# A change to a kernel

A Trainium2 kernel in Tile for eight cores. Each change is traced through the code before it is run; then its result is given, and at the end why.

## The inputs

From the reference program:

~~~python
D_MODEL = 1024
BATCH = 1
SEQ = 1024
DEPTH = 1
CHUNK = 64
N_ATTN_HEADS = 8
HEAD_DIM = 64
ATTN_WIDTH = N_ATTN_HEADS * HEAD_DIM
CONV_GROUPS = 8
CONV_WIDTH_CH = 512
CONV_K = 3
Q_BLOCK = 128
FFN_HIDDEN = int(math.ceil(8 * D_MODEL / 3 / 256) * 256)
RMS_EPS = 1e-6
_COLS = [ATTN_WIDTH, ATTN_WIDTH, ATTN_WIDTH, N_ATTN_HEADS,
         CONV_WIDTH_CH, CONV_WIDTH_CH, CONV_WIDTH_CH,
         D_MODEL, D_MODEL]
IN_COLS = sum(_COLS)
_SPLITS = list(np.cumsum(_COLS)[:-1])
kernel_name = "hybrid_shortconv_fox_sandwich_block"
_drawn_inputs = setup_float32
def setup_float32(seed: int = 0) -> dict:
    key = jax.random.key(0)
    ks = jax.random.split(key, 12)
    f32 = jnp.float32
    def nrm(k, shape, fan_in):
        return jax.random.normal(k, shape, f32) * (fan_in ** -0.5)
    def gain(k):
        return 1.0 + 0.05 * jax.random.normal(k, (DEPTH, D_MODEL), f32)
    return {
        "x": jax.random.normal(ks[0], (BATCH, SEQ, D_MODEL), f32),
        "norm_mix_pre": gain(ks[1]),
        "norm_mix_post": gain(ks[2]),
        "w_in": nrm(ks[3], (DEPTH, D_MODEL, IN_COLS), D_MODEL),
        "b_f": 2.0 + 0.5 * jax.random.normal(ks[4], (DEPTH, N_ATTN_HEADS), f32),
        "conv_w": nrm(ks[5], (DEPTH, CONV_K, CONV_WIDTH_CH), CONV_K),
        "w_branch": nrm(ks[6], (DEPTH, 2, ATTN_WIDTH, D_MODEL), ATTN_WIDTH),
        "w_out": nrm(ks[7], (DEPTH, D_MODEL, D_MODEL), D_MODEL),
        "norm_ffn_pre": gain(ks[8]),
        "norm_ffn_post": gain(ks[9]),
        "w_gate_up": nrm(ks[10], (DEPTH, D_MODEL, 2 * FFN_HIDDEN), D_MODEL),
        "w_down": nrm(ks[11], (DEPTH, FFN_HIDDEN, D_MODEL), FFN_HIDDEN),
    }
def setup_float32(seed=0):
    import zlib
    import numpy as np
    out = dict(_drawn_inputs(seed))
    spreads = {}
    factors = {}
    for name, (base, spread) in spreads.items():
        noise = np.random.default_rng([zlib.crc32(name.encode()), seed]).standard_normal(out[name].shape)
        drawn = base * np.exp(spread * noise) if base else spread * noise
        out[name] = __import__('jax').numpy.asarray(drawn.astype(out[name].dtype))
    for name, factor in factors.items():
        out[name] = (out[name] * factor).astype(out[name].dtype)
    return out
def setup_inputs():
    return {k: jnp.asarray(v).astype(jnp.bfloat16) for k, v in setup_float32(0).items()}
~~~

## The kernel

This version passes the check below.

~~~python
from contextlib import ExitStack
import numpy as np
import ml_dtypes
import concourse.bass as bass
from concourse import mybir
from concourse.libnrt import (
    PhysicalAddress,
    get_dma_mask_from_physical,
    logical_to_physical_core_id,
)
BF = mybir.dt.bfloat16
F32 = mybir.dt.float32
AF = mybir.ActivationFunctionType
OP = mybir.AluOpType
AX = mybir.AxisListType
EPS = 1e-6
GROUPS = [list(range(8))]
def input_shard_spec():
    return {
        "b_f": (None, ("core_a", "core_b", "hbm")),
        "conv_w": (None, None, ("core_a", "core_b")),
    }
def _consts():
    t = np.zeros((128, 128 * 3 + 24), np.float32)
    i = np.arange(128)
    t[:, 0:128] = np.eye(128)
    t[:, 128:256] = np.where(i[None, :] <= i[:, None], 0.0, -1e30)
    t[:, 256:384] = i[:, None] <= i[None, :]
    for b in range(8):
        for s in range(3):
            t[32 * s + b, 384 + 3 * b + s] = 1.0
    return t.astype(ml_dtypes.bfloat16)
def _parity():
    return np.array([[1 - r % 2, r % 2] for r in range(8)], np.float32).astype(ml_dtypes.bfloat16)
def kernel(tc, ins, outs):
    nc = tc.nc
    out = outs[0]
    x_d = ins["x"][0]
    w_in = ins["w_in"][0]
    def kview(ap):
        return ap.rearrange("(k p) n -> p k n", p=128)
    with (
        tc.sbuf_pool(name="const", bufs=1) as cp,
        tc.sbuf_pool(name="big", bufs=1) as bp,
        tc.sbuf_pool(name="work", bufs=1) as sb,
        tc.sbuf_pool(name="rot", bufs=2) as rot,
        tc.psum_pool(name="psA", bufs=2) as psA,
        tc.psum_pool(name="psB", bufs=4) as psB,
        ExitStack() as stack,
    ):
        def big(kb, shape, dt, name):
            return bp.tile(shape, dt, name=name, offset=int(kb * 1024))
        w_b = big(88, [128, 2, 4, 1024], BF, "w_b")
        ctab = nc.inline_tensor(_consts(), name="ctab")
        cst = cp.tile([128, 408], BF, name="cst")
        g1r = cp.tile([8, 128], BF, name="g1r")
        nc.scalar.dma_start(out=cst[:], in_=ctab[:, :])
        nc.scalar.dma_start(out=w_b[:, 1, 0:1, 0:768], in_=kview(ins["w_branch"][0, 1, 0:128, 0:768]))
        nc.scalar.preload_act_table_set("natural_log_exp_and_others")
        pid = nc.partition_id()
        par = pid % 2
        wt = big(50, [128, 512], BF, "wt")
        nc.vector.memset(wt[:], 0.0)
        ptab = nc.inline_tensor(_parity(), name="ptab")
        ident = cst[:, 0:128]
        cmask = cst[:, 128:256]
        sel = cst[0:96, 384:408].rearrange("p (b s) -> p b s", s=3)
        w_vf = big(152.25, [128, 8, 65], BF, "w_vf")
        w_qk = big(153.5, [128, 8, 128], BF, "w_qk")
        w_cv = big(155.5, [128, 3, 8, 128], BF, "w_cv")
        w_g = big(161.5, [128, 8, 256], BF, "w_g")
        x_own = big(120, [128, 1024], BF, "x_own")
        bf_b = cp.tile([128, 1], BF, name="bf_b")
        pm_b = cp.tile([128, 2], BF, name="pm_b")
        gst = cp.tile([27, 128], BF, name="gst")
        nc.sync.dma_start(
            out=x_own[:], in_=x_d.rearrange("(h r) f -> h r f", h=2)[:, bass.ds(pid * 64, 64), :]
        )
        nc.sync.dma_start(out=w_qk[:, :, 0:64], in_=kview(w_in[:, bass.ds(pid * 64, 64)]))
        nc.sync.dma_start(out=w_qk[:, :, 64:128], in_=kview(w_in[:, bass.ds(pid * 64 + 512, 64)]))
        nc.sync.dma_start(out=w_vf[:, :, 0:64], in_=kview(w_in[:, bass.ds(pid * 64 + 1024, 64)]))
        nc.sync.dma_start(out=w_vf[:, :, 64:65], in_=kview(w_in[:, bass.ds(pid + 1536, 1)]))
        nc.sync.dma_start(
            out=w_g[:, 0:5], in_=kview(w_in[0:640, bass.ds(pid * 256 + 3080, 256)])
        )
        nc.gpsimd.dma_start(out=g1r[:], in_=ins["norm_mix_pre"][0].rearrange("(k p) -> k p", p=128))
        nc.gpsimd.dma_start(
            out=pm_b[:], in_=ptab[bass.ds(pid, 1), :].rearrange("a b -> (a b)").partition_broadcast(128)
        )
        nc.gpsimd.dma_start(out=bf_b[:], in_=ins["b_f"][0].partition_broadcast(128))
        hs = [big(122 + h, [128, 8, 64], BF, f"hs{h}") for h in range(2)]
        def load_rest():
            nc.vector.tensor_copy(out=w_g[:, 5, 0:1], in_=hs[1][:, 7, 63:64])
            nc.sync.dma_start(
                out=w_g[:, 5:8], in_=kview(w_in[640:1024, bass.ds(pid * 256 + 3080, 256)])
            )
            for j in (1, 2, 0):
                nc.sync.dma_start(
                    out=w_cv[:, j],
                    in_=kview(w_in[:, bass.ds((pid - par) * 64 + 1544 + 512 * j, 128)]),
                )
            for j, nm in enumerate(("norm_mix_post", "norm_ffn_pre")):
                nc.sync.dma_start(
                    out=gst[8 * j : 8 * j + 8, :], in_=ins[nm][0].rearrange("(k p) -> k p", p=128)
                )
            nc.sync.dma_start(out=gst[16:19, :], in_=ins["conv_w"][0])
            nc.sync.dma_start(
                out=gst[19:27, :], in_=ins["norm_ffn_post"][0].rearrange("(k p) -> k p", p=128)
            )
            nc.sync.dma_start(
                out=w_b[:, 1, 0:1, 768:1024], in_=kview(ins["w_branch"][0, 1, 0:128, 768:1024])
            )
            nc.sync.dma_start(out=w_b[:, 1, 1:4], in_=kview(ins["w_branch"][0, 1, 128:512]))
            nc.sync.dma_start(out=w_b[:, 0], in_=kview(ins["w_branch"][0, 0]))
            for j in range(2):
                nc.sync.dma_start(
                    out=w_o[:, 4 * j : 4 * j + 4], in_=kview(ins["w_out"][0, 512 * j : 512 * j + 512])
                )
        w_o = big(104, [128, 8, 1024], BF, "w_o")
        wgu = ins["w_gate_up"][0]
        wdn = ins["w_down"][0]
        w_gu = {}
        def load_gu(g, j, mark=None, k0=0, k1=8):
            if j == 0 and k0 == 0:
                w_gu[g] = big(8 * g, [128, 2, 8, 256], BF, f"w_gu{g}")
            if mark is not None:
                nc.vector.tensor_copy(out=w_gu[g][0 : mark.shape[0], j, k0, 0:1], in_=mark)
            c = 2816 * j + g * 256
            nc.sync.dma_start(
                out=w_gu[g][:, j, k0:k1], in_=kview(wgu[128 * k0 : 128 * k1, c : c + 256])
            )
        g1f = cp.tile([128, 8], F32, name="g1f")
        eps1 = cp.tile([128, 1], F32, name="eps1")
        nc.vector.memset(eps1[:], EPS)
        ut = cp.tile([128, 128], F32, name="ut")
        nc.gpsimd.tensor_copy(out=ut[:], in_=cst[:, 256:384])
        ones_f = cp.tile([128, 128], F32, name="ones_f")
        nc.gpsimd.memset(ones_f[:], 1.0)
        ones_b = cp.tile([128, 128], BF, name="ones_b")
        nc.gpsimd.memset(ones_b[:], 1.0)
        hT = big(136, [128, 2, 8, 512], BF, "hT")
        q_aug = big(72.5, [67, 1024], BF, "q_aug")
        k_aug = big(74.5, [67, 1024], BF, "k_aug")
        nc.gpsimd.memset(q_aug[64:67, :], 1.0)
        v_sb = big(76.5, [128, 8, 64], BF, "v_sb")
        f_sb = sb.tile([128, 8], F32, name="f_sb")
        junk = big(44, [128, 1024], BF, "junk")
        def rstd_of(ss, name, n=1, bias=None):
            lnv = rot.tile([128, n], F32, name=name + "l", tag=f"lnv{n}")
            nc.scalar.activation(
                lnv[:], ss, AF.Ln, bias=eps1[:] if bias is None else bias, scale=1.0 / 1024
            )
            r = rot.tile([128, n], F32, name=name, tag=f"rstd{n}")
            nc.scalar.activation(r[:], lnv[:], AF.Exp, scale=-0.5)
            return r
        pmf = cp.tile([128, 2], F32, name="pmf")
        bff = cp.tile([128, 1], F32, name="bff")
        rcv = sb.tile([128, 8, 192], BF, name="rcv")
        rcv1 = sb.tile([128, 8, 128], BF, name="rcv1")
        ybr = [sb.tile([64, 8, 64], BF, name=f"ybr{h}") for h in range(2)]
        ET = mybir.EngineType
        order = ExitStack()
        order.enter_context(
            tc.manual_schedule(engines={ET.PE, ET.Pool, ET.SP, ET.Activation, ET.DVE})
        )
        exch = ExitStack()
        cc = exch.enter_context(
            tc.collective(
                replica_groups=GROUPS,
                shared_outs=[hT[:], rcv[:], ybr[0][:], rcv1[:], ybr[1][:]],
                sems=8,
            )
        )
        def send(k, dst, src):
            n = cc.remote_dma_broadcast_einops(
                dst[:], src[:], remote_sem=cc.sems[k], rearrange="R p S f -> S p R f"
            )
            return lambda: cc.wait_inc(cc.sems[k], n, acquire=[dst[:]])
        def send_h(h, q):
            ks = slice(4 * q, 4 * q + 4)
            n = cc.remote_dma_broadcast_einops(
                hT[:, h, ks].rearrange("p k (r f) -> p k r f", f=64), hs[h][:, ks],
                remote_sem=cc.sems[4 + 2 * h + q], repeat="R p k f -> S p k R f",
            )
            return lambda: cc.wait_inc(cc.sems[4 + 2 * h + q], n, acquire=[hT[:, h, ks]])
        def warm(n, w=512):
            p = psB.tile([128, 512], F32, name="warm", tag="B")
            for _ in range(n):
                nc.tensor.matmul(p[:, 0:w], lhsT=wt[:, 0:128], rhs=wt[:, 0:w], start=True, stop=True)
        cs_ = [sb.tile([96, 128], BF, name=f"cs{c}") for c in range(2)]
        for c in range(2):
            nc.gpsimd.memset(cs_[c][:], 0.0)
        ss0 = sb.tile([128, 1], F32, name="ss0")
        ss1 = sb.tile([128, 1], F32, name="ss1")
        nc.scalar.activation(junk[:, 0:512], x_own[:, 0:512], AF.Square, accum_out=ss0[:])
        nc.vector.tensor_tensor_reduce(
            out=junk[:, 512:1024], in0=x_own[:, 512:1024], in1=x_own[:, 512:1024],
            scale=1.0 / 1024, scalar=EPS, op0=OP.mult, op1=OP.add, accum_out=ss1[:],
        )
        r0 = rstd_of(ss0[:], "r0", bias=ss1[:])
        warm(11)
        pg1 = psB.tile([128, 8], F32, name="pg1", tag="B")
        nc.tensor.matmul(pg1[:], lhsT=g1r[:], rhs=ident[0:8, 0:8], start=True, stop=True)
        dr = big(52, [128, 128], BF, "dr")
        nc.vector.tensor_scalar(dr[:], ident, r0[:], None, OP.mult)
        nc.vector.tensor_copy(out=g1f[:], in_=pg1[:])
        ptr = []
        for q in range(2):
            ptr.append(psA.tile([128, 4, 128], F32, name=f"ptr{q}", tag="A"))
            for k in range(4):
                kk = 4 * q + k
                nc.tensor.matmul(
                    ptr[q][:, k], lhsT=x_own[:, kk * 128 : (kk + 1) * 128], rhs=dr[:],
                    start=True, stop=True,
                )
        ptx = psB.tile([128, 8, 128], BF, name="ptx", tag="B")
        for k in range(8):
            nc.tensor.transpose(ptx[:, k], x_own[:, k * 128 : (k + 1) * 128], ident)
        xT = sb.tile([128, 8, 128], BF, name="xT")
        nc.scalar.copy(out=xT[:], in_=ptx[:])
        wh = []
        for h in range(2):
            for q in range(2):
                ks = slice(4 * q, 4 * q + 4)
                nc.vector.tensor_tensor(
                    out=hs[h][:, ks], in0=ptr[q][:, :, 64 * h : 64 * h + 64],
                    in1=g1f[:, ks].unsqueeze(2).to_broadcast([128, 4, 64]), op=OP.mult,
                )
                wh.append(send_h(h, q))
        warm(9)
        wh[0]()
        nc.gpsimd.tensor_copy(out=pmf[:], in_=pm_b[:])
        nc.gpsimd.tensor_copy(out=bff[:], in_=bf_b[:])
        for w in wh[1:]:
            w()
        load_rest()
        order.close()
        stack.enter_context(tc.manual_schedule(engines={ET.PE, ET.Pool, ET.SP}))
        def h_rows(c, k):
            return hT[:, c, k, :]
        def h_block(b, k):
            return hT[:, b // 4, k, 128 * (b % 4) : 128 * (b % 4) + 128]
        pvf = {}
        def vf(b):
            if b % 4 == 0:
                pvf[b // 4] = psB.tile([128, 4, 65], F32, name="pvf", tag="B")
            p = pvf[b // 4]
            for k in range(8):
                nc.tensor.matmul(
                    p[:, b % 4], lhsT=h_block(b, k), rhs=w_vf[:, k, :],
                    start=(k == 0), stop=(k == 7),
                )
        def f_out(c):
            nc.scalar.activation(
                f_sb[:, 4 * c : 4 * c + 4].unsqueeze(2), pvf[c][:, :, 64:65], AF.Identity, bias=bff[:]
            )
        def v_out(c):
            nc.vector.tensor_copy(out=v_sb[:, 4 * c : 4 * c + 4, :], in_=pvf[c][:, :, 0:64])
        pqk = {}
        def qk(c, k0=0, k1=8):
            if k0 == 0:
                pqk[c] = psB.tile([128, 512], F32, name="pqk", tag="B")
            for k in range(k0, k1):
                nc.tensor.matmul(
                    pqk[c][:], lhsT=w_qk[:, k, :], rhs=h_rows(c, k),
                    start=(k == 0), stop=(k == 7),
                )
        def qk_out(c):
            p = pqk[c]
            nc.scalar.mul(out=q_aug[0:64, c * 512 : (c + 1) * 512], in_=p[0:64, :], mul=0.125)
            nc.vector.tensor_copy(out=k_aug[0:64, c * 512 : (c + 1) * 512], in_=p[64:128, :])
        fn = sb.tile([128, 8], F32, name="fn")
        finc = sb.tile([128, 8], F32, name="finc")
        fpre = sb.tile([128, 8], F32, name="fpre")
        def forget_a(c):
            cl = slice(4 * c, 4 * c + 4)
            a = sb.tile([128, 4], F32, name=f"fa{c}")
            nc.scalar.activation(a[:], f_sb[:, cl], AF.Abs)
            e = sb.tile([128, 4], F32, name=f"fe{c}")
            nc.scalar.activation(e[:], a[:], AF.Exp, scale=-1.0)
            l = sb.tile([128, 4], F32, name=f"fl{c}")
            nc.scalar.activation(l[:], e[:], AF.Ln, bias=1.0)
            nc.vector.scalar_tensor_tensor(
                fn[:, cl], f_sb[:, cl], 0.0, l[:], OP.min, OP.subtract, reverse1=True
            )
            m = 4 * c + 4
            nc.vector.tensor_tensor_scan(finc[:, 0:m], ones_f[:, 0:m], fn[:, 0:m], 0.0, OP.mult, OP.add)
            nc.vector.tensor_tensor(out=fpre[:, cl], in0=finc[:, cl], in1=fn[:, cl], op=OP.subtract)
        def forget_p(c):
            cl = slice(4 * c, 4 * c + 4)
            pc = psB.tile([4, 128], F32, name="pc", tag="B")
            nc.tensor.matmul(pc[:], lhsT=fn[:, cl], rhs=ut[:], start=True, stop=False)
            nc.tensor.matmul(pc[:], lhsT=fpre[:, cl], rhs=ones_f[:], start=False, stop=True)
            return pc
        def forget_d(c, pc):
            cs = cs_[c]
            nc.vector.tensor_copy(out=cs[0:4, :], in_=pc[:])
            r1 = sb.tile([4, 128], F32, name=f"cr1{c}")
            nc.vector.tensor_tensor(out=r1[:], in0=pc[:], in1=cs[0:4, :], op=OP.subtract)
            nc.vector.tensor_copy(out=cs[32:36, :], in_=r1[:])
            mid = sb.tile([4, 128], BF, name=f"cmid{c}")
            nc.vector.tensor_copy(out=mid[:], in_=r1[:])
            nc.vector.tensor_tensor(out=cs[64:68, :], in0=r1[:], in1=mid[:], op=OP.subtract)
        def forget_c(c):
            pk = psB.tile([3, 512], F32, name="pk", tag="B")
            for b in range(4):
                nc.tensor.matmul(
                    pk[:, b * 128 : (b + 1) * 128], lhsT=sel[:, b, :], rhs=cs_[c][:],
                    start=True, stop=True,
                )
            nc.vector.tensor_copy(out=k_aug[64:67, c * 512 : (c + 1) * 512], in_=pk[:])
        snd = sb.tile([128, 8, 192], BF, name="snd")
        snd1 = sb.tile([128, 8, 128], BF, name="snd1")
        z = big(54, [128, 514], BF, "z")
        gc = big(56.25, [128, 514], F32, "gc")
        gb_sb = big(58.5, [128, 512], F32, "gb_sb")
        dw = [big(60.5 + 0.25 * t, [128, 128], BF, f"dw{t}") for t in range(3)]
        pcv = {}
        def conv_mm(j, k0=0, k1=8):
            if k0 == 0:
                pcv[j] = psB.tile([128, 512], F32, name=f"pcv{j}", tag="B")
            p = pcv[j]
            for k in range(k0, k1):
                nc.tensor.matmul(
                    p[:], lhsT=w_cv[:, j, k, :], rhs=hT[:, bass.ds(par, 1), k, :],
                    start=(k == 0), stop=(k == 7),
                )
            if k1 < 8:
                return
            if j == 2:
                ph = psB.tile([128, 2, 2], F32, name="ph", tag="B")
                for jj in (1, 2):
                    for k in range(8):
                        nc.tensor.matmul(
                            ph[:, jj - 1], lhsT=w_cv[:, jj, k, :], rhs=hT[:, 0, k, 510:512],
                            start=(k == 0), stop=(k == 7),
                        )
            if j == 1:
                nc.scalar.copy(out=gc[:, 2:514], in_=p[:])
            elif j == 2:
                nc.vector.tensor_tensor(out=z[:, 2:514], in0=p[:], in1=gc[:, 2:514], op=OP.mult)
                nc.scalar.copy(out=gc[:, 0:2], in_=ph[:, 0])
                nc.vector.scalar_tensor_tensor(
                    z[:, 0:2], ph[:, 1], pmf[:, 1:2], gc[:, 0:2], OP.mult, OP.mult
                )
            else:
                nc.scalar.copy(out=gb_sb[:], in_=p[:])
        turn = [0]
        def sigmoid(p, shape, at):
            i = turn[0] = turn[0] + 1
            e = big(at + 2 * (i % 2), [128, *shape], F32, f"sge{i}")
            nc.scalar.activation(e[:], p, AF.Exp, scale=-1.0)
            l = big(at + 4 + 2 * (i % 2), [128, *shape], F32, f"sgl{i}")
            nc.scalar.activation(l[:], e[:], AF.Ln, bias=1.0)
            return l
        pgt = {}
        def gate(m, h, k0=0, k1=8):
            if k0 == 0:
                pgt[m, h] = psB.tile([128, 8, 64], F32, name="pgt", tag="B")
            p = pgt[m, h]
            for k in range(k0, k1):
                nc.tensor.matmul(
                    p[:], lhsT=w_g[:, k, 128 * m : 128 * m + 128], rhs=h_rows(h, k),
                    start=(k == 0), stop=(k == 7),
                )
        def gate_in(m, h):
            return sigmoid(pgt[m, h][:], (8, 64), 62.5)
        def gate_fin(m, h, l):
            o = 64 * m
            nc.scalar.activation((snd1 if h else snd)[:, :, o : o + 64], l[:], AF.Exp, scale=-1.0)
        def gate_out(m, h):
            gate_fin(m, h, gate_in(m, h))
        ybs = [sb.tile([64, 8, 64], BF, name=f"ybs{h}") for h in range(2)]
        p_sb, pT, ris, sps, rss, nms = {}, {}, {}, {}, {}, {}
        def att_s(i, mx=True):
            L = (i + 1) * 128
            s_ps = sps[i] = psA.tile([128, 1024], F32, name="s_ps", tag="A")
            for c0 in range(0, L, 512):
                c1 = min(L, c0 + 512)
                last = c1 == L
                nc.tensor.matmul(
                    s_ps[:, c0:c1], lhsT=q_aug[:, i * 128 : (i + 1) * 128], rhs=k_aug[:, c0:c1],
                    start=True, stop=not last,
                )
                if last:
                    nc.tensor.matmul(
                        s_ps[:, L - 128 : L], lhsT=ident, rhs=cmask, start=False, stop=True
                    )
            if mx:
                att_m(i)
        def att_m(i):
            L = (i + 1) * 128
            nms[i] = rot.tile([128, 1], F32, name="nm")
            nc.vector.tensor_reduce(nms[i][:], sps[i][:, 0:L], AX.X, OP.max, negate=True)
        def att_e(i):
            L = (i + 1) * 128
            p_sb[i] = big(46 + 2 * (i % 2), [128, 1024], BF, f"p_sb{i}")
            rss[i] = rot.tile([128, 1], F32, name="rs")
            nc.scalar.activation(
                p_sb[i][:, 0:L], sps[i][:, 0:L], AF.Exp, bias=nms[i][:], accum_out=rss[i][:]
            )
        def att_n(i):
            ris[i] = rot.tile([128, 1], F32, name="ri")
            nc.vector.reciprocal(ris[i][:], rss[i][:])
        pts = {}
        def att_t(i, evac=True):
            pT[i] = big(50 + 2 * (i % 2), [128, 8, 128], BF, f"pT{i}")
            for c0 in range(0, i + 1, 4):
                c1 = min(i + 1, c0 + 4)
                pt = pts[i, c0] = psB.tile([128, 4, 128], F32, name="pt", tag="B")
                for j in range(c0, c1):
                    nc.tensor.matmul(
                        pt[:, j - c0], lhsT=p_sb[i][:, j * 128 : (j + 1) * 128], rhs=ident,
                        start=True, stop=True,
                    )
                if evac:
                    att_c(i, c0, i % 2 if i < 4 else c0 == 0)
        def att_c(i, c0, on_act):
            c1 = min(i + 1, c0 + 4)
            eng = nc.scalar.copy if on_act else nc.vector.tensor_copy
            eng(out=pT[i][:, c0:c1], in_=pts[i, c0][:, 0 : c1 - c0])
        pos = {}
        def att_v(i, evac=True):
            po = pos[i] = psB.tile([128, 64], F32, name="po", tag="B")
            for j in range(i + 1):
                nc.tensor.matmul(
                    po[:], lhsT=pT[i][:, j], rhs=v_sb[:, j, :], start=(j == 0), stop=(j == i)
                )
            if evac:
                att_o(i)
        def att_o(i):
            for t in range(2):
                ps = slice(64 * t, 64 * t + 64)
                nc.vector.tensor_scalar(
                    ybs[i // 4][:, 2 * (i % 4) + t, :], pos[i][ps, :], ris[i][ps, :], None, OP.mult
                )
        x2T = sb.tile([128, 8, 128], BF, name="x2T")
        h2T = sb.tile([128, 8, 128], BF, name="h2T")
        def bc_rows(t):
            return t.unsqueeze(2).to_broadcast([128, 8, 64])
        def bc_chunks(t):
            return t.unsqueeze(1).to_broadcast([128, 8, 64])
        ysum = {}
        def heads_t(h):
            ysum[h] = rot.tile([128, 4, 64], BF, name="ys")
            p = psB.tile([128, 4, 64], F32, name="pyt", tag="B")
            for j in range(4):
                nc.tensor.matmul(
                    p[:, j], lhsT=ybr[h][:, 2 * j : 2 * j + 2, :].rearrange("p s f -> p (s f)"),
                    rhs=ident[0:64, 0:64], start=True, stop=True,
                )
            return p
        def branch(h, i):
            p = psA.tile([128, 8, 64], F32, name=f"pab{i}", tag="A")
            for c in range(8):
                for j in range(4):
                    nc.tensor.matmul(
                        p[:, c], lhsT=w_b[:, i, j, c * 128 : (c + 1) * 128],
                        rhs=ysum[h][:, j] if i else rcv[:, 2 * j + h, 128:192],
                        start=(j == 0), stop=(j == 3),
                    )
            return p
        def branch_b(h):
            if h:
                return [None, branch(h, 1)]
            pab = psA.tile([128, 2, 8, 64], F32, name="pab", tag="A")
            for c in range(8):
                for j in range(4):
                    nc.tensor.matmul(
                        pab[:, 1, c], lhsT=w_b[:, 1, j, c * 128 : (c + 1) * 128],
                        rhs=ysum[h][:, j], start=(j == 0), stop=(j == 3),
                    )
            return pab
        def branch_a(h, pab):
            if h:
                pab[0] = branch(h, 0)
                return
            for c in range(8):
                for j in range(4):
                    nc.tensor.matmul(
                        pab[:, 0, c], lhsT=w_b[:, 0, j, c * 128 : (c + 1) * 128],
                        rhs=rcv[:, 2 * j + h, 128:192], start=(j == 0), stop=(j == 3),
                    )
        def merge(h, pab, between=None):
            g = (rcv1 if h else rcv)[:, :, 0:128].rearrange("p (j c) (m f) -> p j c m f", j=2, m=2)
            def fold(t):
                return t.rearrange("p (c m) f -> p c m f", m=2)
            m1 = mtmp[2 * h]
            m2 = mtmp[2 * h + 1]
            nc.vector.tensor_tensor(out=fold(m2[:]), in0=g[:, 1], in1=fold(pab[1][:] if h else pab[:, 1]), op=OP.mult)
            if between is not None:
                between()
            nc.vector.tensor_tensor(out=fold(m1[:]), in0=g[:, 0], in1=fold(pab[0][:] if h else pab[:, 0]), op=OP.mult)
            mg = rot.tile([128, 8, 64], BF, name="mg")
            nc.vector.tensor_tensor(out=mg[:], in0=m1[:], in1=m2[:], op=OP.add)
            return mg
        def wout(h, mg):
            pm = psA.tile([128, 8, 64], F32, name="pm", tag="A")
            for c in range(8):
                for k in range(8):
                    nc.tensor.matmul(
                        pm[:, c], lhsT=w_o[:, k, c * 128 : (c + 1) * 128], rhs=mg[:, k],
                        start=(k == 0), stop=(k == 7),
                    )
            return pm
        def wout_t(pm):
            t = rot.tile([128, 8, 64], F32, name="tch", tag="tch", bufs=2)
            nc.vector.tensor_tensor(out=t[:], in0=pm[:], in1=bc_rows(gvf[:, 0]), op=OP.mult)
            return t
        def square(src):
            sq = rot.tile([128, 8, 64], BF, name="sq")
            nc.scalar.activation(sq[:], src, AF.Square)
            return sq
        def colsum(sq):
            ps = psA.tile([128, 64], F32, name="pss", tag="A")
            for c in range(8):
                nc.tensor.matmul(ps[:], lhsT=ones_b[:], rhs=sq[:, c], start=(c == 0), stop=(c == 7))
            return ps
        def chain1b(h, r, t, between=None):
            hs = slice(64 * h, 64 * h + 64)
            u = rot.tile([128, 8, 64], F32, name="uch", bufs=1)
            nc.vector.tensor_tensor(out=u[:], in0=t[:], in1=bc_chunks(r[:]), op=OP.mult)
            nc.vector.tensor_tensor(out=x2T[:, :, hs], in0=u[:], in1=xT[:, :, hs], op=OP.add)
            if between is not None:
                between()
            return square(x2T[:, :, hs])
        def chain1b_split(r, t):
            ua = rot.tile([128, 8, 64], F32, name="uch", bufs=1)
            sq = rot.tile([128, 8, 64], BF, name="sq")
            def bc(n_):
                return r[:].unsqueeze(1).to_broadcast([128, n_, 64])
            PARTS = ((0, 3, nc.vector), (3, 3, nc.vector), (6, 2, nc.gpsimd))
            for k, n_, eng in PARTS:
                eng.tensor_tensor(out=ua[:, k : k + n_], in0=t[:, k : k + n_], in1=bc(n_), op=OP.mult)
            for k, n_, eng in PARTS:
                eng.tensor_tensor(
                    out=x2T[:, k : k + n_, 0:64], in0=ua[:, k : k + n_], in1=xT[:, k : k + n_, 0:64],
                    op=OP.add,
                )
            for k, n_, eng in PARTS[0:2]:
                nc.scalar.activation(sq[:, k : k + n_], x2T[:, k : k + n_, 0:64], AF.Square)
            nc.vector.tensor_tensor(
                out=sq[:, 6:8], in0=x2T[:, 6:8, 0:64], in1=x2T[:, 6:8, 0:64], op=OP.mult
            )
            return sq
        def chain2_split(t2, r2):
            for k, n_, eng in ((6, 2, nc.gpsimd), (0, 3, nc.vector), (3, 3, nc.vector)):
                eng.tensor_tensor(
                    out=h2T[:, k : k + n_, 0:64], in0=t2[:, k : k + n_],
                    in1=r2[:].unsqueeze(1).to_broadcast([128, n_, 64]), op=OP.mult,
                )
        def chain1t(h):
            hs = slice(64 * h, 64 * h + 64)
            t2 = rot.tile([128, 8, 64], F32, name="t2ch", tag="tch", bufs=2)
            nc.vector.tensor_tensor(out=t2[:], in0=x2T[:, :, hs], in1=bc_rows(gvf[:, 1]), op=OP.mult)
            return t2
        def chain2(h, t2, r2):
            hs = slice(64 * h, 64 * h + 64)
            nc.vector.tensor_tensor(out=h2T[:, :, hs], in0=t2[:], in1=bc_chunks(r2[:]), op=OP.mult)
        gsb = cp.tile([128, 27], F32, name="gsb")
        gvf = gsb[:, 0:16].rearrange("p (j k) -> p j k", j=2)
        cwf = gsb[:, 16:19]
        g4f = gsb[:, 19:27]
        mtmp = {}
        RA = slice(0, 64)
        RB = slice(64, 128)
        qk(0)
        for b in range(4):
            vf(b)
        f_out(0)
        forget_a(0)
        qk(1)
        forget_d(0, forget_p(0))
        for b in range(4, 8):
            vf(b)
        qk_out(0)
        v_out(0)
        f_out(1)
        forget_a(1)
        gate(0, 0)
        forget_c(0)
        gate_out(0, 0)
        qk_out(1)
        v_out(1)
        gate(1, 0, 0, 4)
        stack.enter_context(tc.manual_schedule(engines={ET.Activation, ET.DVE}))
        att_s(0)
        att_e(0)
        gate(1, 0, 4, 8)
        att_n(0)
        att_s(1)
        att_t(0)
        att_e(1)
        gate_out(1, 0)
        pc = forget_p(1)
        conv_mm(1, 0, 4)
        att_n(1)
        att_v(0)
        att_s(2)
        att_t(1)
        att_e(2)
        forget_d(1, pc)
        conv_mm(1, 4, 8)
        pgs = psB.tile([128, 27], F32, name="pgs", tag="B")
        nc.tensor.matmul(pgs[:], lhsT=gst[:], rhs=ident[0:27, 0:27], start=True, stop=True)
        att_n(2)
        nc.vector.tensor_copy(out=gsb[:], in_=pgs[:])
        for t in range(3):
            nc.gpsimd.tensor_scalar(dw[t][:], ident, cwf[:, t : t + 1], None, OP.mult)
        att_v(1)
        att_s(3)
        att_t(2, False)
        att_c(2, 0, True)
        att_e(3)
        forget_c(1)
        conv_mm(2, 0, 5)
        att_n(3)
        load_gu(0, 0, rss[3][:])
        att_v(2)
        att_t(3)
        conv_mm(2, 5, 8)
        att_v(3)
        w1 = send(1, ybr[0], ybs[0])
        load_gu(0, 1, ybs[0][:, 7, 63:64])
        load_gu(1, 0, k1=2)
        w1()
        att_s(4)
        att_e(4)
        conv_mm(0)
        att_n(4)
        pcc = psB.tile([128, 8, 64], F32, name="pcc", tag="B")
        for t in range(3):
            nc.tensor.matmul(pcc[:], lhsT=dw[t][:], rhs=z[:, t : t + 512], start=(t == 0), stop=(t == 2))
        nc.vector.tensor_tensor(
            out=snd[:, :, 128:192], in0=pcc[:],
            in1=gb_sb[:].rearrange("p (s f) -> p s f", f=64), op=OP.mult,
        )
        w0 = send(0, rcv, snd)
        for k in range(4):
            mtmp[k] = big(153.5 + 2 * k, [128, 8, 64], F32, f"mt{k}")
        load_gu(1, 0, snd[:, 7, 191:192], k0=2)
        for g, j in ((1, 1), (2, 0), (2, 1), (3, 0), (3, 1), (4, 0), (4, 1)):
            load_gu(g, j)
        att_s(5, False)
        gate(0, 1, 0, 2)
        pyt = heads_t(0)
        nc.scalar.copy(out=ysum[0][:], in_=pyt[:])
        att_t(4, False)
        att_c(4, 0, True)
        att_m(5)
        att_c(4, 4, False)
        att_e(5)
        gate(0, 1, 2, 4)
        pab = branch_b(0)
        att_n(5)
        att_v(4)
        att_s(6)
        att_t(5, False)
        att_c(5, 0, True)
        att_c(5, 4, False)
        att_e(6)
        w0()
        branch_a(0, pab)
        mg = merge(0, pab, lambda: att_n(6))
        att_v(5, False)
        gate(0, 1, 4, 8)
        l0 = gate_in(0, 1)
        att_s(7)
        att_o(5)
        att_t(6, False)
        att_c(6, 0, True)
        att_c(6, 4, True)
        att_e(7)
        pm = wout(0, mg)
        sq = square(pm[:])
        gate_fin(0, 1, l0)
        att_n(7)
        t = wout_t(pm)
        att_v(6)
        gate(1, 1, 0, 2)
        ps = colsum(sq)
        att_t(7, False)
        r = rstd_of(ps[:], "rm", 64)
        att_c(7, 0, True)
        att_c(7, 4, True)
        gate(1, 1, 2, 4)
        att_v(7, False)
        sq = chain1b_split(r, t)
        att_o(7)
        w3 = send(3, ybr[1], ybs[1])
        load_gu(5, 0, ybs[1][:, 7, 63:64])
        t2 = chain1t(0)
        gate(1, 1, 4, 6)
        ps = colsum(sq)
        gate(1, 1, 6, 8)
        pfill = psA.tile([128, 512], F32, name="pfill", tag="A")
        for _ in range(3):
            nc.tensor.matmul(pfill[:, 0:384], lhsT=ident, rhs=cst[:, 0:384], start=True, stop=True)
        r2 = rstd_of(ps[:], "r2", 64)
        gate_out(1, 1)
        chain2_split(t2, r2)
        w3()
        w2 = send(2, rcv1, snd1)
        w2()
        exch.close()
        aT = big(136, [128, 22, 128], BF, "aT")
        def ffn_up(c0, n_, rs, mid={}):
            nr = rs.stop - rs.start
            bank = psB.tile([128, 2, 256], F32, name="pgu", tag="B")
            pg, pu = (bank[:, j, 0 : n_ * nr].rearrange("p (c r) -> p c r", c=n_) for j in range(2))
            for c in range(n_):
                if c in mid:
                    mid[c]()
                g, cc = divmod(c0 + c, 2)
                for j, p in ((0, pg), (1, pu)):
                    for k in range(8):
                        nc.tensor.matmul(
                            p[:, c], lhsT=w_gu[g][:, j, k, cc * 128 : (cc + 1) * 128],
                            rhs=h2T[:, k, rs], start=(k == 0), stop=(k == 7),
                        )
            return c0, n_, rs, pg, pu
        def ffn_act(c0, n_, rs, pg, pu):
            nr = rs.stop - rs.start
            l = sigmoid(pg, (n_, nr), FT)
            i = turn[0]
            s = big(FT + 8 + 2 * (i % 2), [128, n_, nr], F32, f"sgs{i}")
            nc.scalar.activation(s[:], l[:], AF.Exp, scale=-1.0)
            t = big(FT + 12 + 2 * (i % 2), [128, n_, nr], F32, f"sgt{i}")
            nc.vector.tensor_tensor(out=t[:], in0=s[:], in1=pg, op=OP.mult)
            nc.vector.tensor_tensor(out=aT[:, c0 : c0 + n_, rs], in0=t[:], in1=pu, op=OP.mult)
        FT = 120
        pb = {}
        def mid0a():
            pyt = heads_t(1)
            nc.vector.tensor_copy(out=ysum[1][:], in_=pyt[:])
            load_gu(5, 1, ysum[1][:, 3, 63:64])
            load_gu(6, 0)
            load_gu(6, 1)
            for g in range(7, 11):
                for j in range(2):
                    load_gu(g, j)
        def mid0b():
            pb[0] = branch_b(1)
            branch_a(1, pb[0])
        u = ffn_up(0, 4, RA, {2: mid0a, 3: mid0b})
        mg = merge(1, pb[0])
        cB = {}
        def mid1():
            pm = wout(1, mg)
            cB["sq"] = square(pm[:])
            cB["t"] = wout_t(pm)
        u1 = ffn_up(4, 4, RA, {2: mid1})
        ps = colsum(cB["sq"])
        r = rstd_of(ps[:], "rm", 64)
        cB[0] = chain1b(1, r, cB["t"], lambda: ffn_act(*u))
        cB[1] = chain1t(1)
        u2 = ffn_up(8, 4, RA)
        x2 = [big(154 + 2 * h, [64, 1024], BF, f"x2{h}") for h in range(2)]
        pt = {}
        def mid3():
            pt[0] = psA.tile([128, 8, 128], BF, name="pt2", tag="A")
            for k in range(8):
                nc.tensor.transpose(pt[0][:, k], x2T[:, k], ident)
            ps = colsum(cB[0])
            r2 = rstd_of(ps[:], "r2", 64)
            chain2(1, cB[1], r2)
        u3 = ffn_up(12, 4, RA, {1: mid3})
        ffn_act(*u1)
        nc.scalar.copy(out=x2[0][:].rearrange("p (k f) -> p k f", k=8), in_=pt[0][0:64])
        nc.vector.tensor_copy(out=x2[1][:].rearrange("p (k f) -> p k f", k=8), in_=pt[0][64:128])
        ffn_act(*u2)
        u = u3
        w_d = []
        def load_d(g, at):
            t = big(at, [128, 2, 1024], BF, f"w_d{g}")
            nc.sync.dma_start(out=t[:], in_=kview(wdn[g * 256 : (g + 1) * 256, :]))
            w_d.append(t)
        for g in range(8):
            load_d(g, 88 + 4 * g)
        for g in range(8, 11):
            load_d(g, 142 + 4 * (g - 8))
        for c0, rs in ((0, RB), (4, RB), (8, RB), (12, RB), (16, RA), (16, RB), (20, RA), (20, RB)):
            u2 = ffn_up(c0, min(4, 22 - c0), rs)
            ffn_act(*u)
            u = u2
        ffn_act(*u)
        def down(p, o0, n_, h, c0, c1, first=0):
            for j in range(n_):
                o_ = first + o0 + j
                for c in range(c0, c1):
                    nc.tensor.matmul(
                        p[:, o0 + j], lhsT=w_d[c // 2][:, c % 2, o_ * 128 : o_ * 128 + 128],
                        rhs=aT[:, c, 64 * h : 64 * h + 64], start=(c == c0), stop=(c == c1 - 1),
                    )
        part = [big(124 + 2 * h, [128, 8, 64], F32, f"part{h}") for h in range(3)]
        ff = [big(130 + 2 * h, [128, 8, 64], F32, f"ff{h}") for h in range(2)]
        fg = [big(158 + h, [128, 8, 64], BF, f"fg{h}") for h in range(2)]
        sqf = [big(160 + h, [128, 8, 64], BF, f"sqf{h}") for h in range(2)]
        o = [big(162, [64, 1024], BF, "oA"), big(120, [64, 1024], BF, "oB")]
        def total(p, t, h, o0, n_):
            ks = slice(o0, o0 + n_)
            nc.vector.tensor_tensor(out=ff[h][:, ks], in0=p[:], in1=t[:, ks], op=OP.add)
        def scaled(h, o0, n_, eng=nc.vector):
            ks = slice(o0, o0 + n_)
            eng.tensor_tensor(
                out=fg[h][:, ks], in0=ff[h][:, ks],
                in1=g4f[:, ks].unsqueeze(2).to_broadcast([128, n_, 64]), op=OP.mult,
            )
        def squared(h, o0, n_):
            ks = slice(o0, o0 + n_)
            nc.scalar.activation(sqf[h][:, ks], ff[h][:, ks], AF.Square)
        def rows(p, h, k0, k1):
            for k in range(k0, k1):
                nc.tensor.transpose(p[:, k * 128 : k * 128 + 128], fg[h][:, k], ident)
        def rowsum(p, h, k0, k1):
            for k in range(k0, k1):
                nc.tensor.matmul(
                    p[:], lhsT=sqf[h][:, k], rhs=ones_b[:, 0:1], start=(k == 0), stop=(k == 7)
                )
        def finish(h, prow, prs):
            lnr = sb.tile([64, 1], F32, name=f"lnr{h}")
            nc.scalar.activation(lnr[:], prs[:], AF.Ln, bias=eps1[0:64], scale=1.0 / 1024)
            r = sb.tile([64, 1], F32, name=f"rf{h}")
            nc.scalar.activation(r[:], lnr[:], AF.Exp, scale=-0.5)
            return r
        def o_out(h, prow, r, q0, q1):
            for q in range(q0, q1):
                cs_ = slice(q * 256, q * 256 + 256)
                nc.vector.scalar_tensor_tensor(
                    o[h][:, cs_], prow[:, cs_], r[:], x2[h][:, cs_], OP.mult, OP.add
                )
        pa = psA.tile([128, 8, 64], F32, name="pfa", tag="A")
        down(pa, 0, 8, 0, 0, 10)
        pb_ = psA.tile([128, 8, 64], F32, name="pfb", tag="A")
        down(pb_, 0, 8, 1, 0, 13)
        nc.vector.tensor_copy(out=part[0][:], in_=pa[:])
        nc.scalar.copy(out=part[1][:], in_=pb_[:])
        for j in range(2):
            pa = psB.tile([128, 4, 64], F32, name=f"pfa2{j}", tag="B")
            down(pa, 0, 4, 0, 10, 18 + 2 * j, 4 * j)
            ks = slice(4 * j, 4 * j + 4)
            nc.vector.tensor_tensor(out=part[2][:, ks], in0=pa[:], in1=part[0][:, ks], op=OP.add)
        pa0 = psA.tile([128, 4, 64], F32, name="pfa3", tag="A")
        pa1 = psB.tile([128, 4, 64], F32, name="pfa4", tag="B")
        down(pa0, 0, 4, 0, 18, 22)
        total(pa0, part[2], 0, 0, 4)
        squared(0, 0, 4)
        scaled(0, 0, 4, nc.gpsimd)
        down(pa1, 0, 4, 0, 20, 22, 4)
        total(pa1, part[2], 0, 4, 4)
        squared(0, 4, 4)
        scaled(0, 4, 4)
        pb0 = psA.tile([128, 4, 64], F32, name="pfb2", tag="A")
        pb1 = psB.tile([128, 3, 64], F32, name="pfb3", tag="B")
        pb2 = psB.tile([128, 1, 64], F32, name="pfb4", tag="B")
        down(pb0, 0, 3, 1, 13, 22)
        prow = [psB.tile([64, 1024], BF, name="prow0", tag="B")]
        prs = [psA.tile([64, 1], F32, name="prs0", tag="A")]
        rowsum(prs[0], 0, 0, 8)
        rows(prow[0], 0, 0, 8)
        down(pb0, 3, 1, 1, 13, 22)
        rf = [finish(0, prow[0], prs[0])]
        o_out(0, prow[0], rf[0], 0, 1)
        total(pb0, part[1], 1, 0, 4)
        squared(1, 0, 4)
        o_out(0, prow[0], rf[0], 1, 2)
        down(pb1, 0, 3, 1, 13, 22, 4)
        total(pb1, part[1], 1, 4, 3)
        squared(1, 4, 3)
        down(pb2, 0, 1, 1, 13, 22, 7)
        prow.append(psB.tile([64, 1024], BF, name="prow1", tag="B"))
        prs.append(psA.tile([64, 1], F32, name="prs1", tag="A"))
        rowsum(prs[1], 1, 0, 4)
        total(pb2, part[1], 1, 7, 1)
        squared(1, 7, 1)
        o_out(0, prow[0], rf[0], 2, 3)
        scaled(1, 0, 4)
        scaled(1, 4, 3)
        scaled(1, 7, 1)
        o_out(0, prow[0], rf[0], 3, 4)
        rowsum(prs[1], 1, 4, 8)
        rows(prow[1], 1, 0, 8)
        rf.append(finish(1, prow[1], prs[1]))
        o_out(1, prow[1], rf[1], 0, 4)
        SENDS = [(h, q) for h in range(2) for q in range(4)]
        o_all = {(h, q): big(16 * h + 4 * q, [64, 8, 256], BF, f"o_all{h}{q}") for h, q in SENDS}
        with tc.collective(
            replica_groups=GROUPS, shared_outs=[o_all[t][:] for t in SENDS], sems=8,
            alternate_barrier_sems=True,
        ) as cc:
            for arm in tc.SwitchCoreId([mybir.EngineType.Pool], n=128):
                lg = arm.logical
                rk = lg % 8
                base = lg - rk
                def phys(t):
                    return logical_to_physical_core_id(base + t, arm.node_id_4, trn_type="TRN2")
                dst = phys(0)
                to = PhysicalAddress.from_phys(dst)
                if rk:
                    for i, (h, q) in enumerate(SENDS):
                        cc.remote_dma(
                            o_all[h, q][:, rk, :], o[h][:, q * 256 : q * 256 + 256],
                            remote_sem=cc.sems[i], pid=to.pnc, routing_id=to.rid,
                            dma_engine_mask=get_dma_mask_from_physical(arm.pa.phys, dst),
                        )
                else:
                    cc.wait_entry_barrier(synchronizes=[o_all[t][:] for t in SENDS])
                    tot = sum(
                        bin(get_dma_mask_from_physical(phys(t), dst)).count("1") for t in range(1, 8)
                    )
                    for i, t in enumerate(SENDS):
                        cc.wait_inc(cc.sems[i], tot, acquire=[o_all[t][:]])
        with tc.If(pid == 0):
            for h in range(2):
                for q in range(4):
                    if q == 3:
                        nc.sync.dma_start(out=out[0, 512 * h : 512 * h + 64, :], in_=o[h][:])
                    nc.sync.dma_start(
                        out=out[0, 512 * h + 64 : 512 * h + 512, q * 256 : q * 256 + 256].rearrange(
                            "(s p) f -> p s f", p=64
                        ),
                        in_=o_all[h, q][:, 1:8],
                    )
~~~

## The check

Each version is built for the chip and then run in the instruction-level simulator with its race detector on. The run must end, and the outputs must be finite and agree with the reference within bounds. A version can fail by a data race, a semaphore race, a deadlock, NaN or inf, wrong values, a read of memory that it has not written, or a refusal by the build. The simulator fills memory that was never written with NaN and refuses most reads of bytes that still belong to an earlier tile. Tile gives a tile its slot at its first write; tiles of one tag take their slots in the order in which the code first writes them, while other ready work may be reordered; a deadlock over slots is found when the kernel is built.

## Change 1, to the kernel above

~~~diff
--- before.py
+++ after.py
@@ -689,6 +689,7 @@
         att_o(7)
         w3 = send(3, ybr[1], ybs[1])
         load_gu(5, 0, ybs[1][:, 7, 63:64])
+        load_gu(5, 1, k1=2)
         t2 = chain1t(0)
         gate(1, 1, 4, 6)
         ps = colsum(sq)
@@ -701,6 +702,7 @@
         chain2_split(t2, r2)
         w3()
         w2 = send(2, rcv1, snd1)
+        load_gu(5, 1, snd1[:, 7, 127:128], k0=2)
         w2()
         exch.close()
         aT = big(136, [128, 22, 128], BF, "aT")
@@ -733,7 +735,6 @@
         def mid0a():
             pyt = heads_t(1)
             nc.vector.tensor_copy(out=ysum[1][:], in_=pyt[:])
-            load_gu(5, 1, ysum[1][:, 3, 63:64])
             load_gu(6, 0)
             load_gu(6, 1)
             for g in range(7, 11):
@@ -755,7 +756,7 @@
         cB[0] = chain1b(1, r, cB["t"], lambda: ffn_act(*u))
         cB[1] = chain1t(1)
         u2 = ffn_up(8, 4, RA)
-        x2 = [big(154 + 2 * h, [64, 1024], BF, f"x2{h}") for h in range(2)]
+        x2 = [big(154 + h, [128, 512], BF, f"x2{h}") for h in range(2)]
         pt = {}
         def mid3():
             pt[0] = psA.tile([128, 8, 128], BF, name="pt2", tag="A")
@@ -766,8 +767,12 @@
             chain2(1, cB[1], r2)
         u3 = ffn_up(12, 4, RA, {1: mid3})
         ffn_act(*u1)
-        nc.scalar.copy(out=x2[0][:].rearrange("p (k f) -> p k f", k=8), in_=pt[0][0:64])
-        nc.vector.tensor_copy(out=x2[1][:].rearrange("p (k f) -> p k f", k=8), in_=pt[0][64:128])
+        for h in range(2):
+            for t in range(2):
+                (nc.vector.tensor_copy if h else nc.scalar.copy)(
+                    out=x2[h][64 * t : 64 * t + 64, :].rearrange("p (k f) -> p k f", k=4),
+                    in_=pt[0][64 * h : 64 * h + 64, 4 * t : 4 * t + 4],
+                )
         ffn_act(*u2)
         u = u3
         w_d = []
@@ -796,7 +801,7 @@
         ff = [big(130 + 2 * h, [128, 8, 64], F32, f"ff{h}") for h in range(2)]
         fg = [big(158 + h, [128, 8, 64], BF, f"fg{h}") for h in range(2)]
         sqf = [big(160 + h, [128, 8, 64], BF, f"sqf{h}") for h in range(2)]
-        o = [big(162, [64, 1024], BF, "oA"), big(120, [64, 1024], BF, "oB")]
+        o = [big(162 + h, [128, 512], BF, f"o{h}") for h in range(2)]
         def total(p, t, h, o0, n_):
             ks = slice(o0, o0 + n_)
             nc.vector.tensor_tensor(out=ff[h][:, ks], in0=p[:], in1=t[:, ks], op=OP.add)
@@ -811,16 +816,20 @@
             nc.scalar.activation(sqf[h][:, ks], ff[h][:, ks], AF.Square)
         def rows(p, h, k0, k1):
             for k in range(k0, k1):
-                nc.tensor.transpose(p[:, k * 128 : k * 128 + 128], fg[h][:, k], ident)
+                t = k // 4
+                nc.tensor.transpose(
+                    p[64 * t : 64 * t + 64, (k % 4) * 128 : (k % 4) * 128 + 128], fg[h][:, k], ident
+                )
         def rowsum(p, h, k0, k1):
             for k in range(k0, k1):
                 nc.tensor.matmul(
-                    p[:], lhsT=sqf[h][:, k], rhs=ones_b[:, 0:1], start=(k == 0), stop=(k == 7)
+                    p[:], lhsT=sqf[h][:, k].unsqueeze(1).to_broadcast([128, 2, 64]),
+                    rhs=ones_b[:, 0:1], start=(k == 0), stop=(k == 7),
                 )
         def finish(h, prow, prs):
-            lnr = sb.tile([64, 1], F32, name=f"lnr{h}")
-            nc.scalar.activation(lnr[:], prs[:], AF.Ln, bias=eps1[0:64], scale=1.0 / 1024)
-            r = sb.tile([64, 1], F32, name=f"rf{h}")
+            lnr = sb.tile([128, 1], F32, name=f"lnr{h}")
+            nc.scalar.activation(lnr[:], prs[:], AF.Ln, bias=eps1[:], scale=1.0 / 1024)
+            r = sb.tile([128, 1], F32, name=f"rf{h}")
             nc.scalar.activation(r[:], lnr[:], AF.Exp, scale=-0.5)
             return r
         def o_out(h, prow, r, q0, q1):
@@ -854,8 +863,8 @@
         pb1 = psB.tile([128, 3, 64], F32, name="pfb3", tag="B")
         pb2 = psB.tile([128, 1, 64], F32, name="pfb4", tag="B")
         down(pb0, 0, 3, 1, 13, 22)
-        prow = [psB.tile([64, 1024], BF, name="prow0", tag="B")]
-        prs = [psA.tile([64, 1], F32, name="prs0", tag="A")]
+        prow = [psB.tile([128, 512], BF, name="prow0", tag="B")]
+        prs = [psA.tile([128, 1], F32, name="prs0", tag="A")]
         rowsum(prs[0], 0, 0, 8)
         rows(prow[0], 0, 0, 8)
         down(pb0, 3, 1, 1, 13, 22)
@@ -868,24 +877,25 @@
         total(pb1, part[1], 1, 4, 3)
         squared(1, 4, 3)
         down(pb2, 0, 1, 1, 13, 22, 7)
-        prow.append(psB.tile([64, 1024], BF, name="prow1", tag="B"))
-        prs.append(psA.tile([64, 1], F32, name="prs1", tag="A"))
+        prow.append(psB.tile([128, 512], BF, name="prow1", tag="B"))
+        prs.append(psA.tile([128, 1], F32, name="prs1", tag="A"))
         rowsum(prs[1], 1, 0, 4)
         total(pb2, part[1], 1, 7, 1)
         squared(1, 7, 1)
-        o_out(0, prow[0], rf[0], 2, 3)
         scaled(1, 0, 4)
         scaled(1, 4, 3)
         scaled(1, 7, 1)
-        o_out(0, prow[0], rf[0], 3, 4)
         rowsum(prs[1], 1, 4, 8)
         rows(prow[1], 1, 0, 8)
         rf.append(finish(1, prow[1], prs[1]))
-        o_out(1, prow[1], rf[1], 0, 4)
-        SENDS = [(h, q) for h in range(2) for q in range(4)]
-        o_all = {(h, q): big(16 * h + 4 * q, [64, 8, 256], BF, f"o_all{h}{q}") for h, q in SENDS}
+        o_out(1, prow[1], rf[1], 0, 2)
+        SENDS = [(h, q, t) for h in range(2) for q in range(2) for t in range(2)]
+        o_all = {
+            (h, q): big(8 * h + 4 * q, [128, 8, 256], BF, f"o_all{h}{q}")
+            for h in range(2) for q in range(2)
+        }
         with tc.collective(
-            replica_groups=GROUPS, shared_outs=[o_all[t][:] for t in SENDS], sems=8,
+            replica_groups=GROUPS, shared_outs=[t[:] for t in o_all.values()], sems=8,
             alternate_barrier_sems=True,
         ) as cc:
             for arm in tc.SwitchCoreId([mybir.EngineType.Pool], n=128):
@@ -897,27 +907,33 @@
                 dst = phys(0)
                 to = PhysicalAddress.from_phys(dst)
                 if rk:
-                    for i, (h, q) in enumerate(SENDS):
+                    for i, (h, q, t) in enumerate(SENDS):
+                        ps = slice(64 * t, 64 * t + 64)
                         cc.remote_dma(
-                            o_all[h, q][:, rk, :], o[h][:, q * 256 : q * 256 + 256],
+                            o_all[h, q][ps, rk, :], o[h][ps, q * 256 : q * 256 + 256],
                             remote_sem=cc.sems[i], pid=to.pnc, routing_id=to.rid,
                             dma_engine_mask=get_dma_mask_from_physical(arm.pa.phys, dst),
                         )
                 else:
-                    cc.wait_entry_barrier(synchronizes=[o_all[t][:] for t in SENDS])
+                    cc.wait_entry_barrier(synchronizes=[t[:] for t in o_all.values()])
                     tot = sum(
                         bin(get_dma_mask_from_physical(phys(t), dst)).count("1") for t in range(1, 8)
                     )
-                    for i, t in enumerate(SENDS):
-                        cc.wait_inc(cc.sems[i], tot, acquire=[o_all[t][:]])
+                    for i, (h, q, t) in enumerate(SENDS):
+                        cc.wait_inc(cc.sems[i], tot, acquire=[o_all[h, q][64 * t : 64 * t + 64]])
         with tc.If(pid == 0):
             for h in range(2):
-                for q in range(4):
-                    if q == 3:
-                        nc.sync.dma_start(out=out[0, 512 * h : 512 * h + 64, :], in_=o[h][:])
-                    nc.sync.dma_start(
-                        out=out[0, 512 * h + 64 : 512 * h + 512, q * 256 : q * 256 + 256].rearrange(
-                            "(s p) f -> p s f", p=64
-                        ),
-                        in_=o_all[h, q][:, 1:8],
-                    )
+                for q in range(2):
+                    if q == 1:
+                        nc.sync.dma_start(
+                            out=out[0, 512 * h : 512 * h + 64, :].rearrange("p (t f) -> t p f", t=2),
+                            in_=o[h][:],
+                        )
+                    for t in range(2):
+                        c = 512 * t + 256 * q
+                        nc.sync.dma_start(
+                            out=out[0, 512 * h + 64 : 512 * h + 512, c : c + 256].rearrange(
+                                "(s p) f -> p s f", p=64
+                            ),
+                            in_=o_all[h, q][64 * t : 64 * t + 64, 1:8],
+                        )
~~~

### Trace

1. Hunks in order:
   - (a) After `load_gu(5, 0, ...)`, a new unmarked `load_gu(5, 1, k1=2)`.
   - (b) After `send(2, ...)`, the remaining k rows load with a mark from `snd1`.
   - (c) The old `load_gu(5, 1, ysum...)` goes.
   - (d) `x2` becomes two [128,512] tiles at 154 and 155.
   - (e) Four evacuation copies replace two.
   - (f) `o` becomes [128,512] at 162 and 163.
   - (g) `rows` writes PSUM partitions 64t.
   - (h) `rowsum` uses a doubled stationary operand; `finish` uses 128 rows.
   - (i) `prow` is [128,512] BF (tag B) and `prs` [128,1] (tag A).
   - (j) The `o_out` calls are halved.
   - (k) `SENDS` is (h,q,t), with four `o_all` tiles at 0 to 16 KiB.
   - (l) Waits and output DMAs follow the new layout.

2. Hunks a to c. `w_gu[5]` is created by the preceding `load_gu(5, 0, ybs...)`, since `j == 0 and k0 == 0`; it covers 40–48 KiB, with j=1 at 44–48. The calls with j=1 create no new tile. The first loads k 0..1 (44–45 KiB) and the second k 2..7 (45–48 KiB), so all eight k are covered once. The older occupants are `junk` at 44–46 and even `p_sb` at 46–48. `p_sb[6]` was last read by `att_t(6, False)`, written before this point, and the tile's first write already had to wait for it. The first reader is `ffn_up(8, 4, RA)`, which reaches g=5 at c=10, later in the code.

3. Is the mark legal and written? `snd1[:, 7, 127:128]` is [128,1]. It lies in the half that `gate_fin(1, 1)` writes (o=64, columns 64..127), and `gate_out(1, 1)` comes earlier. The DVE copy and the send both only read `snd1`, so they cannot conflict. The DVE copy waits on Activation, which waits on neither this copy nor w2, so no cycle arises.

4. With the `ysum` mark gone, `load_gu(6, 0)` is the first load in `mid0a`. Its tile covers 48–56 KiB, formerly odd `p_sb`, `pT` and `z`, among others. Those accesses (`att_v(7, False)` the last) are recorded, so the first write of `w_gu[6]` gets its own waits. The removed copy produced nothing that another line reads.

5. Spaces. `x2` uses 154–155 and 155–156 (512×2 = 1024 B each). `w_d` 8 to 10 end at 142+12 = 154. The latest old occupants are `mtmp[0]` (153.5–155.5) and `mtmp[1]` (155.5–157.5), used only by `merge(0, ...)`, which is earlier. `o` uses 162–163 and 163–164, inside the former `oA`; `sqf` ends at 162 and `w_g` (161.5–165.5) was last read by the `gate(1, 1)` matmuls. No overlap of live tiles.

6. Evacuation by hand. h=0,t=0: `pt[0][0:64, 0:4]` to `x2[0][0:64]`, 4×128 = 512 columns. h=0,t=1: `pt[0][0:64, 4:8]` to partitions 64..127. h=1,t=1: `pt[0][64:128, 4:8]` to `x2[1][64:128]`. Each is 64 partitions, starting at 0 or 64, with one input, so the two-input quadrant question does not arise. Scalar and Vector read one bank, but in different quadrants, and two dependent engines on a bank are serialised. Thus `x2[h][64t+p, 128kk+f]` holds feature 512t+128kk+f.

7. `rows`: k=0 writes `p[0:64, 0:128]`, k=3 `p[0:64, 384:512]`, k=4 `p[64:128, 0:128]`, k=7 `p[64:128, 384:512]`. Is an output starting at partition 64 allowed? The Trainium skill's TensorE page takes the column tile from the output's start, with 0/32/64/96 as positions; 64 columns from 64 fit the array. Input is [128,64] BF and output [64,128] BF, equal dtypes. `prow` takes 1024 B, one bank. Could a later transpose's flag destroy earlier data? The PSUM page says that bits, not data, are cleared and that a 2-byte transpose never accumulates; every run is 128 elements, even and aligned.

8. `rowsum`: the stationary operand is [128,2,64] with the middle step 0, hence 128 columns; the moving operand is [128,1]; the output is [128,1]. Output row m is the sum over partitions and k of `sqf[p, k, m % 64]`, so rows r and 64+r both hold token r's sum. The partition comes from dim 0 and the later dims are element steps, which an operand pattern can express. Repeated reading is harmless. Whether the builder insists on a two-dimensional `lhsT` is not visible; no printed line shows a refusal. For h=1, k=0..3 and then 4..7 keep one group: start at 0, stop at 7. `squared(1, 7, 1)` precedes the second call.

9. `finish` reads `eps1[:]`, 128 written rows, and yields r [128,1]. `o_out` with q=0,1 covers columns 0..511; for h=0 the two remaining calls are (0,1) and (1,2), for h=1 (0,2). It has a single PSUM tensor input, and `x2` and r start at partition 0. The old (2,3) and (3,4) would exceed 512 and are removed.

10. Slots. Tag B first writes run `pfa20`, `pfa21`, `pfa4`, `prow0`, `pfb3`, `pfb4`, `prow1`. `prow0` now ends at `o_out(..., 1, 2)`, earlier than before. Tag A: `prs1` follows `prs0`, needing `finish(0)` or `total(pb0, ...)`, both ahead. No cycle.

11. Collective. `o_all` tiles are 8×256×2 = 4096 B at 0, 4, 8 and 12 KiB, over former `w_gu` 0 and 1, whose reads end in `ffn_up`; `wait_entry_barrier(synchronizes=...)` names all four. `SENDS` has eight triples for eight semaphores, first (0,0,0), last (1,1,1). Each remote write is [64,256] to [64,256], disjoint in partition half, row rk and tile. Root waits `tot` on each semaphore with the same seven masks, so each semaphore has one use. Could a half be read unacquired? `acquire=[o_all[h, q][64 * t : 64 * t + 64]]` over t=0,1 covers both.

12. Output. For the root's own rows, DRAM [2,64,512] faces SBUF [128,512]; `x_own` is loaded the same way from a [2,64,1024] view, and partition 64t+p meets (t,p). For others, c = 512t+256q gives 0, 512, 256, 768, a full cover; row slot s+1 gives token 512h+64(s+1)+p. Slot 0 of `o_all`, never written, is excluded by `1:8`.

13. Weighing: data layout, semaphore counts and lifetimes all close. The riskiest new access is the step-0 stationary operand beside the transpose into partitions 64..127; the operand rule and the column-tile rule close them on paper. The remaining doubt is a builder refusal. The forecast is a pass.

Verdict before the run: it passes the check (chance of passing: 82 in 100).

### Result

The version was refused by the build.

~~~text
AssertionError: matmul: the stationary operand (lhsT) lowers to [[512, 128], [0, 2], [1, 64]], which must be a [K, M] pattern with exactly one free dimension (got 3 dims including the partition dim); slice or rearrange lhsT so its free dims merge (the compiler back end: "RHS AP can only have one free dimension")
~~~

## Trying a fix

The message names a stationary operand lowered to [[512, 128], [0, 2], [1, 64]]. That is `sqf[h][:, k].unsqueeze(1).to_broadcast([128, 2, 64])` in `rowsum`: an `sqf` row holds 8×64 = 512 elements, then come the repeat of step 0 and the 64 tokens. Step 0 over 2 cannot merge with step 1 over 64, so two free dimensions remain where one is required. Hunk h set it off; step 8 raised the doubt but did not settle it. The repair can still put each token's sum on partitions r and 64+r. Two matmuls with the plain 64-column operand, one per output half, do so without more SBUF. The halves, rows 0..63 and 64..127, share no quadrant, so their accumulation groups are independent. The other printed `lhsT` operands have one free dimension.

~~~diff
--- before.py
+++ after.py
@@ -822,9 +822,10 @@
                 )
         def rowsum(p, h, k0, k1):
-            for k in range(k0, k1):
-                nc.tensor.matmul(
-                    p[:], lhsT=sqf[h][:, k].unsqueeze(1).to_broadcast([128, 2, 64]),
-                    rhs=ones_b[:, 0:1], start=(k == 0), stop=(k == 7),
-                )
+            for t in range(2):
+                for k in range(k0, k1):
+                    nc.tensor.matmul(
+                        p[64 * t : 64 * t + 64, :], lhsT=sqf[h][:, k],
+                        rhs=ones_b[:, 0:1], start=(k == 0), stop=(k == 7),
+                    )
         def finish(h, prow, prs):
             lnr = sb.tile([128, 1], F32, name=f"lnr{h}")
~~~

Each `lhsT` is now [128, 64] with one free dimension, and both output halves are written before `finish` reads 128 rows. For h=1 the halves' groups stay open together between the two `rowsum` calls; they share a bank but no quadrant, so a start clears only its own half. The new risk is the output start at partition 64, which the transposes in `rows` share, and a later refusal the first message hid, such as in the reshaped output DMA. A pass is likely. Chance of passing: 82 in 100.

The patched version passed the check.

The run confirms that the build takes one-free-dimension operands from `rowsum`, and that the kernel's outputs, which use both halves of `prs`, agree with the reference in the simulator; the patched version was not run on a chip. The patch cures the fault and keeps the whole new layout. It gives up the single matmul per k: each `rowsum` over eight k now issues 16 instead of 8. Another place to mend is `squared`, which could store every square twice, in an `sqf` of twice the size that would need a new place in SBUF.

## Why change 1 failed

The deciding rule comes from the build's message: here, without `perf_mode=DoubleRow`, a stationary operand is a [K, M] pattern with one free dimension. Two free dimensions merge only when the outer step equals the inner extent times its step, here 64, and a broadcast's step is 0. Before the change `rowsum` passed the plain `sqf[h][:, k]`, whose only free dimension is the run of 64 tokens.

On a chip. The build refuses this version, so no program exists and nothing reaches a chip.

The trace in hindsight. Step 8 went wrong in its weighing. It reached the right operand and named the doubt, then set it aside with "Repeated reading is harmless" and "no printed line shows a refusal". Its clause "which an operand pattern can express" is false of this stationary operand: the SBUF page's sentence governs where partitions come from, not how many free dims `lhsT` may have. Step 13 repeated this as "the operand rule and the column-tile rule close them on paper", though it left a builder refusal open.

Step 8 counted 128 columns but did not ask whether the free dims merge into one. The printed kernel gave a hint: every other `lhsT` lowers to one free dimension, and `heads_t` flattens its slice with `.rearrange("p s f -> p (s f)")`, while some matmul outputs, such as `p[:]` of shape [128, 8, 64] in `gate`, are left in several dims. That hint is no proof of the rule.

The transposes into partitions 64..127, which step 13 ranked beside it, remain in the patched version. Step 7, on their column tile and on the bits that a start clears, held.

To carry over. When a change gives a matmul without `perf_mode=DoubleRow` a broadcast or rearranged `lhsT`, write out its [step, count] pairs: the free dims must merge into one, and a step-0 repeat in front of a run does not merge.
